# A change to a kernel

A Trainium2 kernel in Tile. Each change is traced through the code before it is run; then its result is given, and at the end why.

## The inputs

From the reference program:

~~~python
D_MODEL = 2048
BATCH = 1
SEQ = 256
DEPTH = 2
HEAD_DIM = 128
D_MIX = D_MODEL
N_HEADS_A = 10
N_HEADS_B = 6
N_HEADS_C = 8
N_HEADS_D = 8
IDX_HEADS = 16
IDX_DIM = 64
TOPK_MAX = 256
DILATED = ((128, 1), (512, 4), (2048, 16))
BLOCK = 128
ROPE_THETA = 10000.0
EPS = 1e-6
A_Q = N_HEADS_A * HEAD_DIM
IDX_Q = IDX_HEADS * IDX_DIM
B_W = N_HEADS_B * HEAD_DIM
C_W = N_HEADS_C * HEAD_DIM
D_W = N_HEADS_D * HEAD_DIM
SPLIT0 = (A_Q, HEAD_DIM, HEAD_DIM, IDX_Q, IDX_DIM, IDX_HEADS, B_W, B_W, B_W, D_MIX)
SPLIT1 = (C_W, C_W, C_W, D_W, D_W, D_W, N_HEADS_D, D_MIX)
IN0 = sum(SPLIT0)
IN1 = sum(SPLIT1)
kernel_name = 'hybrid_dsa_dilated_stickbreak_fox'
F32 = jnp.float32
_drawn_inputs = setup_inputs
def setup_inputs(seed: int = 0) -> dict:
    key = jax.random.key(seed)
    ks = jax.random.split(key, 10)
    nrm = jax.random.normal
    return {
        'x': nrm(ks[0], (BATCH, SEQ, D_MODEL), F32),
        'norm0': 1.0 + 0.02 * nrm(ks[1], (D_MODEL,), F32),
        'w_in0': nrm(ks[2], (D_MODEL, IN0), F32) * D_MODEL ** -0.5,
        'w_out0': nrm(ks[3], (D_MIX, D_MODEL), F32) * D_MIX ** -0.5,
        'norm1': 1.0 + 0.02 * nrm(ks[4], (D_MODEL,), F32),
        'w_in1': nrm(ks[5], (D_MODEL, IN1), F32) * D_MODEL ** -0.5,
        'b_f1': 2.0 + 0.5 * nrm(ks[6], (N_HEADS_D,), F32),
        'w_out1': nrm(ks[7], (D_MIX, D_MODEL), F32) * D_MIX ** -0.5,
        'norm_f': 1.0 + 0.02 * nrm(ks[8], (D_MODEL,), F32),
    }
def setup_inputs(seed=0):
    import zlib
    import numpy as np
    out = dict(_drawn_inputs(seed))
    spreads = {}
    factors = {'norm0': 3.924, 'norm1': 5.709, 'norm_f': 2.864}
    for name, (base, spread) in spreads.items():
        noise = np.random.default_rng([zlib.crc32(name.encode()), seed]).standard_normal(out[name].shape)
        drawn = base * np.exp(spread * noise) if base else spread * noise
        out[name] = __import__('jax').numpy.asarray(drawn.astype(out[name].dtype))
    for name, factor in factors.items():
        out[name] = (out[name] * factor).astype(out[name].dtype)
    return out
~~~

## The kernel

This version passes the check below.

~~~python
import numpy as np
import concourse.bass as bass
import concourse.tile as tile
from concourse import mybir
from concourse._compat import with_exitstack
F32 = mybir.dt.float32
BF16 = mybir.dt.bfloat16
F32R = mybir.dt.float32r
AF = mybir.ActivationFunctionType
OP = mybir.AluOpType
PSUM = bass.MemoryType.PSUM
P = 128
NT = 2
SEQ = 256
D = 2048
KT = D // P
HD = 128
HA, HB, HC, HDD = 10, 6, 8, 8
NI, DI = 16, 64
TOPK = 64
EPS = 1e-6
BIG = 1.0e30
O0 = np.cumsum([0, HA * HD, HD, HD, NI * DI, DI, NI, HB * HD, HB * HD, HB * HD]).tolist()
O1 = np.cumsum([0, HC * HD, HC * HD, HC * HD, HDD * HD, HDD * HD, HDD * HD, HDD]).tolist()
ORDER0 = ["B0", "K", "I0", "I1", "B1", "B2", "B3", "A0", "A2", "A4", "A6", "A8", "B4", "B5"]
ORDER1 = ["C0", "F1", "G1"] + [f"C{h}" for h in range(2, HC)] + [f"D{h}" for h in range(HDD)]
YPOS = {}
for _n in ORDER0:
    if _n[0] in "AB":
        for _j in range(2 if _n[0] == "A" else 1):
            YPOS[f"{_n[0]}{int(_n[1]) + _j}"] = len(YPOS)
def _inter(base, dim):
    half = dim // 2
    r = np.empty(dim, np.int64)
    r[0::2] = base + np.arange(half)
    r[1::2] = base + half + np.arange(half)
    return r
def _run_of(base, h):
    return np.arange(base + h * HD, base + (h + 1) * HD)
def _cols0(n):
    qa, ka, va, iq, ik, iw, qb, kb, vb, g = O0
    h = int(n[1:] or 0)
    if n == "K":
        p = [_inter(ka, HD), _run_of(va, 0), _inter(ik, DI), np.arange(iw, iw + NI)]
    elif n[0] == "I":
        p = [_inter(iq + (8 * h + i) * DI, DI) for i in range(8)]
    elif n[0] == "B":
        p = [_inter(qb + h * HD, HD), _inter(kb + h * HD, HD), _run_of(vb, h), _run_of(g, HA + h)]
    else:
        p = [_inter(qa + h * HD, HD), _inter(qa + (h + 1) * HD, HD), _run_of(g, h), _run_of(g, h + 1)]
    return np.concatenate(p)
def _cols1(n):
    qc, kc, vc, qd, kd, vd, fl, g = O1
    h = int(n[1:])
    if n[0] == "F":
        p = [_run_of(qc, h), _run_of(kc, h), np.arange(fl, fl + HDD)]
    elif n[0] == "G":
        p = [_run_of(vc, h), _run_of(g, h)]
    elif n[0] == "C":
        p = [_run_of(qc, h), _run_of(kc, h), _run_of(vc, h), _run_of(g, h)]
    else:
        p = [_run_of(qd, h), _run_of(kd, h), _run_of(vd, h), _run_of(g, HC + h)]
    return np.concatenate(p)
FIRST = (1, 1, 2, 2, 2, 2, 2, 2, 2)
REST = (4, 4, 4, 4)
def _plan(widths, first):
    out, off = [], 0
    for i, w in enumerate(widths):
        pc, kt = [], 0
        for n in (FIRST if (first and i == 0) else REST):
            pc.append((off, kt, n))
            off += P * n * w
            kt += n
        out.append((w, pc))
    return out
def _tile_w(w, cols, plan):
    parts = []
    for c, (_, pc) in zip(cols, plan):
        wc = w[:, c]
        for _, kt, n in pc:
            parts.append(wc[kt * P:(kt + n) * P].reshape(n, P, -1).transpose(1, 0, 2).reshape(-1))
    return np.ascontiguousarray(np.concatenate(parts))
C0 = [_cols0(n) for n in ORDER0]
C1 = [_cols1(n) for n in ORDER1]
CO = [np.arange(i * 512, (i + 1) * 512) for i in range(4)]
PL0 = _plan([len(c) for c in C0], True)
PL1 = _plan([len(c) for c in C1], False)
PLO = _plan([512] * 4, False)
ROWS0 = np.concatenate([_run_of(0, int(n[1]) + (HA if n[0] == "B" else 0)) for n in YPOS])
CW = 1792
RW = 1280
def _consts():
    q = np.arange(P)[:, None]
    k = np.arange(P)[None, :]
    f = np.float32
    tri = (q <= k).astype(f)
    one = np.ones((P, P), f)
    ntri = -(q >= k).astype(f)
    caus = np.where(k <= q, 0.0, BIG).astype(f)
    nmask = np.concatenate([caus, np.zeros((P, P), f), caus], 1)
    def dil(d):
        c = (d >= 0) & (d <= 128)
        c = c.astype(np.int64) + ((d >= 0) & (d % 4 == 0)) + ((d >= 0) & (d % 16 == 0))
        return np.where(c > 0, -np.log(np.maximum(c, 1).astype(np.float64)), BIG).astype(f)
    bmask = np.concatenate([dil(q - k), dil(q + P - np.arange(SEQ)[None, :])], 1)
    sm = np.where(q < k, 0.0, -BIG).astype(f)
    smask = np.concatenate([sm, sm, np.zeros((P, P), f)], 1)
    return np.ascontiguousarray(np.concatenate([np.eye(P, dtype=f), tri, one, ntri, -one, nmask, bmask, smask], 1))
def _rope():
    f = np.float32
    pos = np.arange(SEQ).astype(f)
    def tab(dim):
        half = dim // 2
        inv = (f(10000.0) ** (-np.arange(half, dtype=f) / f(half))).astype(f)
        ang = pos[:, None] * inv[None, :]
        c, s = np.cos(ang).astype(f), np.sin(ang).astype(f)
        return np.repeat(c, 2, 1), np.stack([-s, s], -1).reshape(SEQ, dim)
    c, s = tab(HD)
    sc = f(-(HD ** -0.5))
    t = np.concatenate([c * sc, c, s * sc, s], 1).astype(f)
    ci, si = tab(DI)
    t = np.concatenate([t, ci, si], 1)
    return np.ascontiguousarray(t.reshape(NT, P, -1).transpose(1, 0, 2).reshape(P, -1))
@with_exitstack
def trunk(ctx, tc, x, xT, g1, w0, wo0, w1, wo1, bf, gf, consts, rope, out):
    nc = tc.nc
    cp = ctx.enter_context(tc.tile_pool(name="cp", bufs=1))
    wp = ctx.enter_context(tc.tile_pool(name="wp", bufs=3))
    hp = ctx.enter_context(tc.tile_pool(name="hp", bufs=2))
    dr = ctx.enter_context(tc.tile_pool(name="dr", bufs=1, space=bass.MemoryType.DRAM))
    pj = ctx.enter_context(tc.tile_pool(name="pj", bufs=2, space=PSUM))
    pa = ctx.enter_context(tc.tile_pool(name="pa", bufs=2, space=PSUM))
    ctx.enter_context(tc.manual_schedule())
    cons = cp.tile([P, CW], F32, name="cons")
    rt = cp.tile([P, NT, RW // 2], F32, name="rt")
    xs = cp.tile([P, NT, D], F32, name="xs")
    x0 = hp.tile([P, KT + SEQ], F32, name="x0", tag="u2", bufs=1)
    g0 = x0[:, 0:KT]
    gn1 = cp.tile([P, KT], F32, name="gn1")
    bfs = cp.tile([P, HDD], F32, name="bfs")
    ident = cons[:, 0:128]
    tri1 = cons[:, 128:384]
    tri = cons[:, 128:256]
    ones = cons[:, 256:384]
    ntri = cons[:, 384:512]
    nones = cons[:, 512:640]
    nmask = cons[:, 640:1024]
    bmask = cons[:, 1024:1408]
    smask = cons[:, 1408:1792]
    xh = cp.tile([P, KT, SEQ], F32R, name="xh")
    xl = cp.tile([P, KT, SEQ], F32R, name="xl")
    yh = cp.tile([P, KT, SEQ], F32R, name="yh")
    yl = cp.tile([P, KT, SEQ], F32R, name="yl")
    ss = cp.tile([P, 3, NT, 5], F32, name="ss")
    rstd = cp.tile([P, 3, NT], F32, name="rstd")
    mhalf = cp.tile([P, NT], F32, name="mhalf")
    nc.vector.memset(ss, 0.0)
    one1 = cp.tile([P, 1], F32, name="one1")
    hr0 = cp.tile([P, NT], F32, name="hr0")
    rr = cp.tile([P, 2, NT], F32, name="rr")
    nr1 = cp.tile([P, NT], F32, name="nr1")
    vA = hp.tile([P, NT, P], F32, name="vA", tag="vt", bufs=1)
    kA = cp.tile([P, SEQ], F32, name="kA")
    ikh = cp.tile([P, 2, SEQ], F32R, name="ikh")
    ikl = cp.tile([P, 2, SEQ], F32R, name="ikl")
    iw = cp.tile([P, NT, NI], F32, name="iw")
    score = cp.tile([P, 384], F32, name="score")
    nbA = score
    logf = cp.tile([P, NT, HDD], F32, name="logf")
    cq = cp.tile([P, NT, HDD], F32, name="cq")
    cT = cp.tile([HDD, SEQ], F32, name="cT")
    cTd = dr.tile([HDD, SEQ], F32, name="cTd")
    r0, r1, r2 = rstd[:, 0, :], rstd[:, 1, :], rstd[:, 2, :]
    BLK = ((0, slice(0, P)), (1, slice(P, 384)))
    jobs = [(w0, PL0[i], n, 0) for i, n in enumerate(ORDER0)]
    jobs += [(wo0, PLO[i], f"P{i}", 1) for i in range(4)]
    jobs += [(w1, PL1[i], n, 0) for i, n in enumerate(ORDER1)]
    jobs += [(wo1, PLO[i], f"Q{i}", 1) for i in range(4)]
    pieces, halves = [], []
    for ji, (wd, (w, pc), _, _) in enumerate(jobs):
        for off, kt0, n in pc:
            for j0 in range(0, n, 2):
                halves.append((ji, len(pieces), kt0 + j0, j0, min(2, n - j0)))
            pieces.append((wd, off, n, w))
    raws, parts = {}, {}
    st = {"load": 0, "split": 0}
    def load():
        i = st["load"]
        if i == len(pieces):
            return
        st["load"] += 1
        wd, off, n, w = pieces[i]
        if i < len(FIRST):
            load_xT(sum(FIRST[:i]))
        if n == 1:
            raws[i] = hp.tile([P, n * w], F32, name="raw", tag="rl")
        else:
            raws[i] = wp.tile([P, n * w], F32, name="raw", tag="raw")
        nc.sync.dma_start(raws[i], wd[off:off + P * n * w].rearrange("(p f) -> p f", p=P))
        if i == len(FIRST):
            nc.sync.dma_start(rt.rearrange("p a b -> p (a b)"), rope)
        if i == len(FIRST) + 1:
            nc.sync.dma_start(cons, consts)
    def split(upto):
        while st["split"] < min(upto, len(halves)):
            i = st["split"]
            st["split"] += 1
            ji, pi, kt, j0, m = halves[i]
            w = pieces[pi][3]
            if jobs[ji][2] == "Q3" and kt < 8:
                hi = xh.rearrange("p a b -> p (a b)")[:, kt * w:(kt + m) * w]
                lo = xl.rearrange("p a b -> p (a b)")[:, kt * w:(kt + m) * w]
            else:
                hi = wp.tile([P, m * w], F32R, name="whi", tag="whi", bufs=4)
                lo = wp.tile([P, m * w], F32R, name="wlo", tag="wlo", bufs=4)
            if ji == 0:
                feed0(kt, m)
            rw = raws[pi][:, j0 * w:(j0 + m) * w]
            nc.scalar.activation(hi, rw, AF.Copy)
            nc.vector.tensor_tensor(lo, rw, hi.bitcast(F32), op=OP.subtract)
            parts[i] = (hi, lo)
            if i + 1 == len(halves) or halves[i + 1][1] != pi:
                load()
    side = []
    clock = {"t": 0.0}
    def start(g):
        n = next(g, None)
        if n is not None:
            side.append([g, n])
    def advance(by):
        for e in list(side):
            e[1] -= by
            if e[1] <= 0:
                try:
                    e[1] = next(e[0])
                except StopIteration:
                    side.remove(e)
    def tick(w):
        clock["t"] += w / 512
        if clock["t"] >= 0.99:
            clock["t"] -= 1.0
            advance(1)
    AHEAD = 3
    hidx = [0]
    def product(o, a, b, wh, wl, kt):
        nc.tensor.matmul(o, a, wh, start=(kt == 0), stop=False)
        nc.tensor.matmul(o, a, wl, start=False, stop=False)
        nc.tensor.matmul(o, b, wh, start=False, stop=(kt == KT - 1))
    def project(ji):
        _, (w, _), name, which = jobs[ji]
        ah, al = (yh, yl) if which else (xh, xl)
        ps = [pj.tile([P, 512], F32, name=f"pj{th}", tag=f"pj{th}") for th in range(NT)]
        mine = [i for i in range(hidx[0], len(halves)) if halves[i][0] == ji]
        hidx[0] = mine[-1] + 1
        def kts(i, ths, cs=slice(0, w)):
            _, _, kt0, _, m = halves[i]
            hi, lo = parts[i]
            for j in range(m):
                kt = kt0 + j
                for th in ths:
                    t = slice(th * P, (th + 1) * P)
                    product(ps[th][:, cs], ah[:, kt, t], al[:, kt, t], hi[:, j * w:(j + 1) * w][:, cs],
                            lo[:, j * w:(j + 1) * w][:, cs], kt)
                tick(w * len(ths) / 2)
        if name == "Q3":
            for i in mine:
                split(i + 1 + AHEAD)
                kts(i, (0,))
            finish(ps, 0)
            for c2 in range(2):
                if c2:
                    ps[1] = pj.tile([P, 512], F32, name="pj1", tag="pj1")
                for i in mine:
                    kts(i, (1,), slice(c2 * 256, (c2 + 1) * 256))
                tail(ps, c2)
            finish(ps, 1)
            return ps
        for i in mine:
            split(i + 1 + AHEAD)
            kts(i, (0, 1))
        return ps
    def rotate(dst, src, cos, sin, r, m):
        n = r * m
        t1 = hp.tile([P, 512], F32, name="rot1", tag="rt1")
        t2 = hp.tile([P, 512], F32, name="rot2", tag="rt2")
        pair = lambda a: a.rearrange("p (r m two) -> p r m two", r=r, two=2)
        wide = lambda a: a.rearrange("p (r m) -> p r m", r=r)
        cb = cos.unsqueeze(1).to_broadcast([P, r, m]) if r > 1 else wide(cos)
        sb = sin.rearrange("p (m two) -> p m two", two=2).unsqueeze(1)
        sb = sb.to_broadcast([P, r, m // 2, 2]) if r > 1 else pair(sin)
        nc.vector.tensor_tensor(wide(t1[:, 0:n]), wide(src), cb, op=OP.mult)
        nc.vector.tensor_tensor(pair(t2[:, 0:n]), pair(src)[:, :, :, ::-1], sb, op=OP.mult)
        nc.gpsimd.tensor_tensor(dst, t1[:, 0:n], t2[:, 0:n], op=OP.add)
    def turn(srcs):
        pt = pa.tile([P, 512], F32, name="tp", tag="tp", bufs=2)
        for i, s in enumerate(srcs):
            nc.tensor.transpose(pt[:, i * P:(i + 1) * P], s, ident)
        return pt
    def qk_turned(qk):
        pt = turn([qk[:, 0:P], qk[:, 256:384], qk[:, P:256], qk[:, 384:512]])
        qkT = hp.tile([P, 512], F32, name="qkT", tag="qkT")
        nc.scalar.activation(qkT, pt, AF.Copy)
        return qkT
    def weigh_out(pT, vs, u, sc, kt):
        po = pa.tile([P, SEQ], F32, name="o", tag="o", bufs=1)
        nc.tensor.matmul(po[:, 0:P], pT[0], vs[0], start=True, stop=True)
        nc.tensor.matmul(po[:, P:SEQ], pT[1], vs[0], start=True, stop=False)
        nc.tensor.matmul(po[:, P:SEQ], pT[2], vs[1], start=False, stop=True)
        y = hp.tile([P, SEQ], F32, name="y", tag="y", bufs=2)
        for th in range(NT):
            t = slice(th * P, (th + 1) * P)
            nc.vector.scalar_tensor_tensor(y[:, t], po[:, t], sc[:, th:th + 1], u[:, t], op0=OP.mult, op1=OP.mult)
        yield 2 if kt == KT - 1 else 3
        pt = turn([y[:, 0:P], y[:, P:SEQ]])
        nc.scalar.activation(yh[:, kt, :], pt[:, 0:SEQ], AF.Copy)
        nc.vector.tensor_tensor(yl[:, kt, :], pt[:, 0:SEQ], yh[:, kt, :].bitcast(F32), op=OP.subtract)
    def softmax_head(qT, kT, nb, vs, u, rs, kt):
        pS = pa.tile([P, 384], F32, name="s", tag="s", bufs=1)
        nc.tensor.matmul(pS[:, 0:P], qT[:, 0:P], kT[:, 0:P], start=True, stop=True)
        nc.tensor.matmul(pS[:, P:384], qT[:, P:SEQ], kT[:, 0:SEQ], start=True, stop=True)
        sn = hp.tile([P, 384], F32, name="sn", tag="sn", bufs=2)
        nm = hp.tile([P, NT], F32, name="nm", tag="nm", bufs=2)
        pr = hp.tile([P, 384], F32, name="pr", tag="pr", bufs=2)
        l = hp.tile([P, NT], F32, name="l", tag="l", bufs=2)
        for th, s in BLK:
            nc.vector.tensor_tensor_reduce(sn[:, s], pS[:, s], nb[:, s], op0=OP.add, op1=OP.min, scale=1.0,
                                           scalar=3.0e38, accum_out=nm[:, th:th + 1])
            nc.scalar.activation(pr[:, s], sn[:, s], AF.Exp, scale=-1.0, bias=nm[:, th:th + 1],
                                 accum_out=l[:, th:th + 1])
        yield 3
        pt = turn([pr[:, 0:P], pr[:, P:SEQ], pr[:, SEQ:384]])
        pT = hp.tile([P, 384], F32, name="pT", tag="pT", bufs=2)
        nc.scalar.activation(pT, pt[:, 0:384], AF.Copy)
        sc = hp.tile([P, NT], F32, name="sc", tag="sc", bufs=2)
        nc.vector.reciprocal(sc, l)
        nc.vector.tensor_tensor(sc, sc, rs, op=OP.mult)
        yield 2
        yield from weigh_out([pT[:, i * P:(i + 1) * P] for i in range(3)], vs, u, sc, kt)
    def sumsq(i, th, c):
        j = hp.tile([P, 512], F32, name="sq", tag="rt1")
        nc.scalar.activation(j, xs[:, th, c * 512:(c + 1) * 512], AF.Square, accum_out=ss[:, i, th, c:c + 1])
    def norm(i, ths=slice(0, NT)):
        r = rstd[:, i, ths]
        nc.vector.tensor_reduce(r, ss[:, i, ths, :], axis=mybir.AxisListType.X, op=OP.add)
        nc.vector.tensor_scalar(r, r, 1.0 / D, EPS, op0=OP.mult, op1=OP.add)
        nc.gpsimd.tensor_tensor(r, r, mhalf[:, ths], op=OP.pow)
    xst, psq = {}, []
    xsum = hp.tile([P, 2, SEQ], F32, name="xsum", tag="rt2")
    def load_xT(kt):
        if kt == 0:
            nc.sync.dma_start(x0, xT[:, 0:KT + SEQ])
            return
        lo, n = kt, 3 if kt == 1 else 2
        if kt == 1:
            xst["a"] = hp.tile([P, 3, SEQ], F32, name="xst", tag="ih", bufs=1)
            t, i = xst["a"], 0
        elif kt in (4, 6):
            if kt == 4:
                xst["b"] = hp.tile([P, 4, SEQ], F32, name="xst", tag="il", bufs=1)
            t, i = xst["b"], kt - 4
        elif kt >= 8:
            t, i = hp.tile([P, 2, SEQ], F32, name="xst", tag=("qk", "qkT")[(kt - 8) // 4]), 0
        else:
            return
        nc.sync.dma_start(t[:, i:i + n, :].rearrange("p a b -> p (a b)"), xT[:, KT + lo * SEQ:KT + (lo + n) * SEQ])
        for j in range(n):
            xst[kt + j] = (t, i + j)
    def xcols(kt, m):
        if kt == 0:
            return x0[:, KT:].unsqueeze(1)
        t, i = xst[kt]
        return t[:, i:i + m, :]
    def feed0(kt, m):
        for k in range(kt, kt + m):
            a = xcols(k, 1)[:, 0, :]
            if k == 0:
                nc.vector.tensor_scalar(xh[:, k, :], a, g0[:, k:k + 1], None, op0=OP.mult)
            else:
                nc.scalar.activation(xh[:, k, :], a, AF.Copy, scale=g0[:, k:k + 1])
            nc.vector.scalar_tensor_tensor(xl[:, k, :], a, g0[:, k:k + 1], xh[:, k, :].bitcast(F32),
                                           op0=OP.mult, op1=OP.subtract)
        for k in (kt,):
            to = xsum[:, k % 2:k % 2 + m, :]
            if k < 2:
                nc.gpsimd.tensor_tensor(to, xcols(k, m), xcols(k, m), op=OP.mult)
                continue
            sq = hp.tile([P, m, SEQ], F32, name="xsq", tag="rt1")
            nc.gpsimd.tensor_tensor(sq, xcols(k, m), xcols(k, m), op=OP.mult)
            nc.gpsimd.tensor_tensor(to, to, sq, op=OP.add)
    def norm0():
        yield 4
        for th in range(NT):
            psq.append(pa.tile([P, 1], F32, name="ssq", tag=("s", "o")[th], bufs=1))
            for j in range(2):
                nc.tensor.matmul(psq[th], xsum[:, j, th * P:(th + 1) * P], one1, start=(j == 0), stop=(j == 1))
        for th in range(NT):
            nc.vector.tensor_scalar(r0[:, th:th + 1], psq[th], 1.0 / D, EPS, op0=OP.mult, op1=OP.add)
        nc.gpsimd.tensor_tensor(r0, r0, mhalf, op=OP.pow)
        for th in range(NT):
            nc.vector.tensor_scalar(rt[:, th, :], rt[:, th, :], r0[:, th:th + 1], None, op0=OP.mult)
        nc.vector.tensor_scalar(hr0, r0, 0.5, None, op0=OP.mult)
    def head_b(ps, h):
        qk = hp.tile([P, 512], F32, name="qk", tag="qk")
        v = hp.tile([P, NT, P], F32, name="v", tag="v")
        u = hp.tile([P, SEQ], F32, name="u", tag="u")
        tg = hp.tile([P, SEQ], F32, name="tg", tag="tg")
        for th in range(NT):
            t = slice(th * P, (th + 1) * P)
            rotate(qk[:, th * 256:(th + 1) * 256], ps[th][:, 0:256], rt[:, th, 0:256], rt[:, th, 256:512], 1, 256)
            nc.scalar.activation(tg[:, t], ps[th][:, 384:512], AF.Tanh, scale=hr0[:, th:th + 1])
            nc.scalar.activation(v[:, th], ps[th][:, 256:384], AF.Copy, scale=r0[:, th:th + 1])
        for th in range(NT):
            t = slice(th * P, (th + 1) * P)
            nc.vector.scalar_tensor_tensor(u[:, t], tg[:, t], 1.0, ps[th][:, 384:512], op0=OP.add, op1=OP.mult)
        yield 4
        qkT = qk_turned(qk)
        yield 2
        yield from softmax_head(qkT[:, 0:256], qkT[:, 256:512], bmask, [v[:, 0], v[:, 1]], u, hr0, YPOS[f"B{h}"])
    def keys_a(ps):
        kr = hp.tile([P, 512], F32, name="kr", tag="qk")
        for th in range(NT):
            rotate(kr[:, th * P:(th + 1) * P], ps[th][:, 0:P], rt[:, th, P:2 * P], rt[:, th, 3 * P:4 * P], 1, P)
            o = 256 + th * P
            rotate(kr[:, o:o + DI], ps[th][:, 256:320], rt[:, th, 512:576], rt[:, th, 576:640], 1, DI)
            nc.gpsimd.tensor_copy(kr[:, o + DI:o + P], kr[:, o:o + DI])
            nc.scalar.activation(vA[:, th, :], ps[th][:, P:2 * P], AF.Copy, scale=r0[:, th:th + 1])
            nc.vector.tensor_scalar(iw[:, th, :], ps[th][:, 320:336], r0[:, th:th + 1], None, op0=OP.mult)
        yield 4
        pt = turn([kr[:, i * P:(i + 1) * P] for i in range(4)])
        nc.scalar.activation(kA, pt[:, 0:256], AF.Copy)
        for j in range(2):
            d = slice(j * DI, (j + 1) * DI)
            nc.scalar.activation(ikh[d, j], pt[d, 256:512], AF.Copy)
            nc.vector.tensor_tensor(ikl[d, j], pt[d, 256:512], ikh[d, j].bitcast(F32), op=OP.subtract)
    def index(ps, c):
        qr = [hp.tile([P, 512], F32, name="iqr", tag="qk") for _ in range(NT)]
        ih = hp.tile([P, NT, 512], F32R, name="ih", tag="ih", bufs=1)
        il = hp.tile([P, NT, 512], F32R, name="il", tag="il", bufs=1)
        for th in range(NT):
            rotate(qr[th], ps[th], rt[:, th, 512:576], rt[:, th, 576:640], 8, DI)
        yield 3
        for th in range(NT):
            pt = turn([qr[th][:, i * P:(i + 1) * P] for i in range(4)])
            nc.scalar.activation(ih[:, th], pt, AF.Copy)
            nc.vector.tensor_tensor(il[:, th], pt, ih[:, th].bitcast(F32), op=OP.subtract)
            yield 2
        for h2 in range(4):
            for th, s in BLK:
                n = P * (th + 1)
                pS = pa.tile([P, 512], F32, name="s", tag="s", bufs=1)
                o = pS[:, 0:2 * n].rearrange("p (a b) -> p a b", a=2)
                a = slice(h2 * P, (h2 + 1) * P)
                nc.tensor.matmul(o, ih[:, th, a], ikh[:, :, 0:n], start=True, stop=False)
                nc.tensor.matmul(o, ih[:, th, a], ikl[:, :, 0:n], start=False, stop=False)
                nc.tensor.matmul(o, il[:, th, a], ikh[:, :, 0:n], start=False, stop=True)
                rl = hp.tile([P, 512], F32, name="rl", tag="rl")
                nc.scalar.activation(rl[:, 0:2 * n], pS[:, 0:2 * n], AF.Relu, scale=DI ** -0.5 * NI ** -0.5)
                for j in range(2):
                    h = 8 * c + 2 * h2 + j
                    first = h == 0
                    nc.vector.scalar_tensor_tensor(score[:, s], rl[:, j * n:(j + 1) * n], iw[:, th, h:h + 1],
                                                   nmask[:, s] if first else score[:, s],
                                                   op0=OP.mult, op1=OP.subtract if first else OP.add)
                yield 1
    def best():
        for r in range(TOPK // 8):
            for th, s in BLK:
                m8 = hp.tile([P, 8], F32, name="m8", tag="m8")
                nc.vector.max(m8, score[:, s])
                nc.vector.match_replace(score[:, s], m8, score[:, s], -3.0e38)
                yield 2
        nc.vector.tensor_scalar(nbA, score, -2.0e38, BIG, op0=OP.is_gt, op1=OP.mult)
        nc.vector.tensor_tensor(nbA, nbA, nmask, op=OP.max)
    def both(a, b):
        yield from a
        yield from b
    def heads_a(ps, h):
        qk = hp.tile([P, 512], F32, name="qk", tag="qk")
        u = hp.tile([P, 2, NT, P], F32, name="u2", tag="u2", bufs=1)
        for th in range(NT):
            rotate(qk[:, th * 256:(th + 1) * 256], ps[th][:, 0:256], rt[:, th, 0:P], rt[:, th, 256:384], 2, P)
            tg = hp.tile([P, 256], F32, name="tg", tag="tg")
            nc.scalar.activation(tg, ps[th][:, 256:512], AF.Tanh, scale=hr0[:, th:th + 1])
            nc.vector.scalar_tensor_tensor(u[:, :, th, :], tg.rearrange("p (a b) -> p a b", a=2), 1.0,
                                           ps[th][:, 256:512].rearrange("p (a b) -> p a b", a=2),
                                           op0=OP.add, op1=OP.mult)
        yield 4
        qkT = qk_turned(qk)
        yield 2
        hs = [softmax_head(qkT[:, j * 256:(j + 1) * 256], kA, nbA, [vA[:, 0], vA[:, 1]],
                           u[:, j].rearrange("p a b -> p (a b)"), hr0, YPOS[f"A{h + j}"]) for j in range(2)]
        start(delay(hs[1], 2))
        yield from hs[0]
    def delay(g, n):
        yield n
        yield from g
    def residual(ps, i, c, ths=(0, 1)):
        for th in ths:
            s = xs[:, th, c * 512:(c + 1) * 512]
            nc.vector.tensor_tensor(s, ps[th], s, op=OP.add)
            sumsq(i, th, c)
            if i == 2 and c < 3:
                nc.gpsimd.tensor_tensor(s, s, gb[c // 2][:, (c % 2) * 512:(c % 2 + 1) * 512], op=OP.mult)
    def feed1(ps, c):
        residual(ps, 1, c)
        yield 2
        for k2 in range(c * 4, c * 4 + 4, 2):
            pt = pa.tile([P, 2, SEQ], F32, name="tp", tag="tp", bufs=2)
            for j in range(2):
                for th in range(NT):
                    nc.tensor.transpose(pt[:, j, th * P:(th + 1) * P], xs[:, th, (k2 + j) * P:(k2 + j + 1) * P], ident)
            for j in range(2):
                kt = k2 + j
                gs = gn1[:, kt:kt + 1]
                nc.scalar.activation(xh[:, kt, :], pt[:, j, :], AF.Copy, scale=gs)
                nc.vector.scalar_tensor_tensor(xl[:, kt, :], pt[:, j, :], gs, xh[:, kt, :].bitcast(F32),
                                               op0=OP.mult, op1=OP.subtract)
            yield 1
        if c == 3:
            norm(1)
            nc.vector.tensor_scalar(rr[:, 0], r1, HD ** -0.5, None, op0=OP.mult)
            nc.vector.tensor_scalar(rr[:, 1], r1, -(HD ** -0.5), None, op0=OP.mult)
            nc.vector.tensor_scalar(nr1, r1, -1.0, None, op0=OP.mult)
    def scaled_qk(ps, sgn):
        qk = hp.tile([P, 512], F32, name="qk", tag="qk")
        for th in range(NT):
            nc.scalar.activation(qk[:, th * 256:th * 256 + P], ps[th][:, 0:P], AF.Copy, scale=rr[:, sgn, th:th + 1])
            nc.vector.tensor_scalar(qk[:, th * 256 + P:(th + 1) * 256], ps[th][:, P:256], r1[:, th:th + 1], None,
                                    op0=OP.mult)
        return qk
    def vg1(ps, o):
        v = hp.tile([P, NT, P], F32, name="v", tag="v")
        u = hp.tile([P, SEQ], F32, name="u", tag="u")
        e = hp.tile([P, SEQ], F32, name="e", tag="tg")
        for th in range(NT):
            t = slice(th * P, (th + 1) * P)
            nc.scalar.activation(e[:, t], ps[th][:, o + P:o + 256], AF.Exp, scale=nr1[:, th:th + 1])
            nc.scalar.activation(v[:, th], ps[th][:, o:o + P], AF.Copy, scale=r1[:, th:th + 1])
        nc.vector.tensor_scalar(e, e, 1.0, 3.0e38, op0=OP.add, op1=OP.min)
        nc.vector.reciprocal(e, e)
        for th in range(NT):
            t = slice(th * P, (th + 1) * P)
            nc.vector.tensor_tensor(u[:, t], ps[th][:, o + P:o + 256], e[:, t], op=OP.mult)
        return v, u
    def forget(ps):
        z = hp.tile([P, NT, HDD], F32, name="fz", tag="fz", bufs=1)
        e = hp.tile([P, NT, HDD], F32, name="fe", tag="fe", bufs=1)
        flat = lambda t: t.rearrange("p a b -> p (a b)")
        for th in range(NT):
            nc.vector.scalar_tensor_tensor(z[:, th], ps[th][:, 256:264], r1[:, th:th + 1], bfs,
                                           op0=OP.mult, op1=OP.add)
        nc.scalar.activation(e, z, AF.Abs)
        nc.scalar.activation(e, e, AF.Exp, scale=-1.0)
        nc.scalar.activation(e, e, AF.Ln, bias=1.0)
        nc.vector.scalar_tensor_tensor(flat(logf), flat(z), 0.0, flat(e), op0=OP.min, op1=OP.subtract)
        yield 5
        pc = pa.tile([P, 512], F32, name="s", tag="s", bufs=1)
        nc.tensor.matmul(pc[:, 0:HDD], tri, logf[:, 0], start=True, stop=True)
        nc.tensor.matmul(pc[:, HDD:2 * HDD], ones, logf[:, 0], start=True, stop=False)
        nc.tensor.matmul(pc[:, HDD:2 * HDD], tri, logf[:, 1], start=False, stop=True)
        nc.tensor.matmul(pc[0:HDD, 256:512], logf[:, 0], tri1, start=True, stop=False)
        nc.tensor.matmul(pc[0:HDD, 384:512], logf[:, 1], tri, start=False, stop=True)
        nc.vector.tensor_copy(flat(cq), pc[:, 0:2 * HDD])
        nc.vector.tensor_copy(cT, pc[0:HDD, 256:512])
        nc.gpsimd.dma_start(cTd, cT)
    def forget_bias(h):
        cb = hp.tile([P, SEQ], F32, name="cb", tag="rl")
        nc.gpsimd.dma_start(cb, cTd[h:h + 1, :].to_broadcast([P, SEQ]))
        nb = hp.tile([P, 384], F32, name="nb", tag="nb")
        yield 6
        nc.vector.scalar_tensor_tensor(nb[:, 0:P], cb[:, 0:P], cq[:, 0, h:h + 1], nmask[:, 0:P],
                                       op0=OP.subtract, op1=OP.add)
        nc.vector.scalar_tensor_tensor(nb[:, P:384], cb, cq[:, 1, h:h + 1], nmask[:, P:384],
                                       op0=OP.subtract, op1=OP.add)
        biases[h] = nb
    biases = {}
    def stick_head(qkT, v, u, kt):
        qT, kT = qkT[:, 0:256], qkT[:, 256:512]
        pZ = pa.tile([P, 384], F32, name="s", tag="s", bufs=1)
        nc.tensor.matmul(pZ[:, P:384], kT[:, 0:P], qT, start=True, stop=True)
        nc.tensor.matmul(pZ[:, 0:P], kT[:, P:256], qT[:, P:256], start=True, stop=True)
        z = hp.tile([P, 384], F32, name="z", tag="sn")
        nc.vector.tensor_tensor(z, pZ, smask, op=OP.add)
        sp = hp.tile([P, 384], F32, name="sp", tag="pr")
        nc.scalar.activation(sp, z, AF.Abs)
        nc.scalar.activation(sp, sp, AF.Exp, scale=-1.0)
        nc.scalar.activation(sp, sp, AF.Ln, bias=1.0)
        nc.vector.scalar_tensor_tensor(sp, z, 0.0, sp, op0=OP.max, op1=OP.add)
        hi, lo = sph[:, P:512], spl[:, P:512]
        nc.scalar.activation(hi, sp, AF.Copy)
        nc.vector.tensor_tensor(lo, sp, hi.bitcast(F32), op=OP.subtract)
        yield 5
        pW = pa.tile([P, 384], F32, name="s", tag="s", bufs=1)
        nc.tensor.matmul(pW, tris[0], hi, start=True, stop=False)
        nc.tensor.matmul(pW, tris[0], lo, start=False, stop=False)
        nc.tensor.matmul(pW[:, P:384], tris[1], sph[:, 0:256], start=False, stop=False)
        nc.tensor.matmul(pW[:, P:384], tris[1], spl[:, 0:256], start=False, stop=True)
        w = hp.tile([P, 384], F32, name="wT", tag="pT")
        nc.vector.tensor_tensor(w, pW, z, op=OP.add)
        nc.scalar.activation(w, w, AF.Exp)
        yield 3
        yield from weigh_out([w[:, P:256], w[:, 256:384], w[:, 0:P]], [v[:, 0], v[:, 1]], u, r1, kt)
    def head_c(ps, h):
        qk = scaled_qk(ps, 0)
        v, u = vg1(ps, 256)
        yield 2
        qkT = qk_turned(qk)
        yield 2
        yield from stick_head(qkT, v, u, h)
    def head_cf(ps, qk):
        v, u = vg1(ps, 0)
        yield 2
        qkT = qk_turned(qk)
        yield 2
        yield from stick_head(qkT, v, u, 1)
    def head_d(ps, h):
        qk = scaled_qk(ps, 1)
        v, u = vg1(ps, 256)
        yield 2
        qkT = qk_turned(qk)
        yield 2
        yield from softmax_head(qkT[:, 0:256], qkT[:, 256:512], biases[h], [v[:, 0], v[:, 1]], u, r1, HC + h)
    def tail(ps, c2):
        s = xs[:, 1, 1536 + c2 * 256:1536 + (c2 + 1) * 256]
        nc.vector.tensor_tensor(s, ps[1][:, c2 * 256:(c2 + 1) * 256], s, op=OP.add)
        j = hp.tile([P, 512], F32, name="sq", tag="rt1")
        nc.scalar.activation(j[:, 0:256], s, AF.Square, accum_out=ss[:, 2, 1, 3 + c2:4 + c2])
    def finish(ps, th):
        if th == 0:
            residual(ps, 2, 3, (th,))
        norm(2, slice(th, th + 1))
        r = r2[:, th:th + 1]
        blk = lambda c: xs[:, th, c * 512:(c + 1) * 512]
        dst = lambda c: out[th * P:(th + 1) * P, c * 512:(c + 1) * 512]
        nc.vector.tensor_scalar(blk(0), blk(0), r, None, op0=OP.mult)
        nc.sync.dma_start(dst(0), blk(0))
        nc.scalar.activation(blk(1), blk(1), AF.Copy, scale=r)
        nc.scalar.dma_start(dst(1), blk(1))
        nc.vector.scalar_tensor_tensor(blk(3), blk(3), r, gb[1][:, 512:1024], op0=OP.mult, op1=OP.mult)
        nc.sync.dma_start(dst(3), blk(3))
        nc.scalar.activation(blk(2), blk(2), AF.Copy, scale=r)
        nc.sync.dma_start(dst(2), blk(2))
    warm = hp.tile([P, 512], BF16, name="warm", tag="u")
    nc.vector.memset(warm, 0.0)
    pw = pa.tile([P, 512], F32, name="s", tag="s", bufs=1)
    for _ in range(10):
        nc.tensor.matmul(pw, warm[:, 0:P], warm, start=True, stop=True)
    nc.vector.memset(mhalf, -0.5)
    nc.vector.memset(one1, 1.0)
    nc.scalar.activation(hr0, mhalf, AF.Copy)
    for _ in range(5):
        load()
    split(2)
    gb, held = [], None
    for ji, (_, _, name, _) in enumerate(jobs):
        ps = project(ji)
        k, h = name[0], int(name[1:] or 0)
        if name == "B0":
            nc.gpsimd.memset(ikh.bitcast(F32), 0.0)
            nc.gpsimd.memset(ikl.bitcast(F32), 0.0)
        if name == "I1":
            nc.gpsimd.dma_start(gn1, g1)
            nc.gpsimd.dma_start(bfs, bf)
            for th in range(NT):
                nc.gpsimd.dma_start(xs[:, th, :], x[th * P:(th + 1) * P, :])
        if name == "P0":
            sph = hp.tile([P, 512], F32R, name="sph", tag="ih", bufs=1)
            spl = hp.tile([P, 512], F32R, name="spl", tag="il", bufs=1)
            for t in (sph, spl):
                nc.gpsimd.memset(t[:, 0:P].bitcast(F32), 0.0)
            tt = hp.tile([P, 2, P], F32R, name="tris", tag="vt", bufs=1)
            nc.scalar.preload_act_table_set("natural_log_exp_and_others")
            tris = [tt[:, 0], tt[:, 1]]
            nc.scalar.activation(tris[0], ntri, AF.Copy)
            nc.scalar.activation(tris[1], nones, AF.Copy)
        if name == "D1":
            for c in range(2):
                gb.append(hp.tile([P, 1024], F32, name="gb", tag=("ih", "il")[c], bufs=1))
                nc.gpsimd.dma_start(gb[c], gf[:, c * 1024:(c + 1) * 1024])
        if name == "B0":
            start(both(norm0(), head_b(ps, 0)))
        elif k == "B":
            start(head_b(ps, h))
        elif k == "K":
            start(keys_a(ps))
        elif k == "I":
            start(both(index(ps, h), best()) if h else index(ps, h))
        elif k == "A":
            start(heads_a(ps, h))
        elif k == "P":
            start(feed1(ps, h))
        elif k == "F":
            held = scaled_qk(ps, 0)
            start(forget(ps))
        elif k == "G":
            start(head_cf(ps, held))
        elif k == "C":
            start(head_c(ps, h))
        elif k == "D":
            start(head_d(ps, h))
        elif k == "Q" and h < 3:
            residual(ps, 2, h)
        if name == "C7" or (k == "D" and h < HDD - 1):
            start(delay(forget_bias(h + 1 if k == "D" else 0), 1))
def kernel(x, norm0, w_in0, w_out0, norm1, w_in1, b_f1, w_out1, norm_f):
    import concourse.bacc as _bacc
    from concourse.bass_utils import run_bass_kernel_spmd as _run
    a = lambda t: np.ascontiguousarray(np.asarray(t))
    w0, wo0, w1, wo1 = (np.asarray(t) for t in (w_in0, w_out0, w_in1, w_out1))
    ins = [
        ("x", a(x).reshape(SEQ, D)),
        ("xT", np.concatenate([np.asarray(norm0).reshape(KT, P).T,
                               a(x).reshape(SEQ, KT, P).transpose(2, 1, 0).reshape(P, KT * SEQ)], axis=1)),
        ("norm1", a(np.asarray(norm1).reshape(KT, P).T)),
        ("w_in0", _tile_w(w0, C0, PL0)),
        ("w_out0", _tile_w(wo0[ROWS0], CO, PLO)),
        ("w_in1", _tile_w(w1, C1, PL1)),
        ("w_out1", _tile_w(wo1, CO, PLO)),
        ("b_f1", a(np.broadcast_to(np.asarray(b_f1)[None, :], (P, HDD)))),
        ("norm_f", a(np.broadcast_to(np.asarray(norm_f)[None, :], (P, D)))),
        ("consts", _consts()),
        ("rope", _rope()),
    ]
    nc = _bacc.Bacc("TRN2", target_bir_lowering=False, num_devices=1)
    arrays, aps = {}, []
    for name, v in ins:
        arrays[f"in_{name}_dram"] = v
        aps.append(nc.dram_tensor(f"in_{name}_dram", v.shape, mybir.dt.from_np(v.dtype), kind="ExternalInput").ap())
    aps.append(nc.dram_tensor("out_0_dram", (SEQ, D), F32, kind="ExternalOutput").ap())
    with tile.TileContext(nc) as tc:
        trunk(tc, *aps)
    r = _run(nc, [arrays], core_ids=[0])
    return r.results[0]["out_0_dram"].reshape(1, SEQ, D)
~~~

## The check

Each version is built for the chip and then run in the instruction-level simulator with its race detector on. The run must end, and the outputs must be finite and agree with the reference within bounds. A version can fail by a data race, a semaphore race, a deadlock, NaN or inf, wrong values, a read of memory that it has not written, or a refusal by the build. The simulator fills memory that was never written with NaN and refuses most reads of bytes that still belong to an earlier tile. Tile gives a tile its slot at its first write; tiles of one tag take their slots in the order in which the code first writes them, while other ready work may be reordered; a deadlock over slots is found when the kernel is built.

## Change 1, to the kernel above

~~~diff
--- before.py
+++ after.py
@@ -104,7 +104,7 @@
         return np.where(c > 0, -np.log(np.maximum(c, 1).astype(np.float64)), BIG).astype(f)
     bmask = np.concatenate([dil(q - k), dil(q + P - np.arange(SEQ)[None, :])], 1)
     sm = np.where(q < k, 0.0, -BIG).astype(f)
-    smask = np.concatenate([sm, sm, np.zeros((P, P), f)], 1)
+    smask = np.concatenate([sm, np.zeros((P, P), f), sm], 1)
     return np.ascontiguousarray(np.concatenate([np.eye(P, dtype=f), tri, one, ntri, -one, nmask, bmask, smask], 1))
 def _rope():
     f = np.float32
@@ -160,9 +160,11 @@
     rr = cp.tile([P, 2, NT], F32, name="rr")
     nr1 = cp.tile([P, NT], F32, name="nr1")
     vA = hp.tile([P, NT, P], F32, name="vA", tag="vt", bufs=1)
-    kA = cp.tile([P, SEQ], F32, name="kA")
-    ikh = cp.tile([P, 2, SEQ], F32R, name="ikh")
-    ikl = cp.tile([P, 2, SEQ], F32R, name="ikl")
+    kA = hp.tile([P, P], F32, name="kA", tag="kA", bufs=1)
+    kAh = hp.tile([P, SEQ], F32R, name="kAh", tag="kAh", bufs=1)
+    kAl = hp.tile([P, SEQ], F32R, name="kAl", tag="kAl", bufs=1)
+    ikh = hp.tile([P, 2, SEQ], F32R, name="ikh", tag="ikh", bufs=1)
+    ikl = hp.tile([P, 2, SEQ], F32R, name="ikl", tag="ikl", bufs=1)
     iw = cp.tile([P, NT, NI], F32, name="iw")
     score = cp.tile([P, 384], F32, name="score")
     nbA = score
@@ -296,11 +298,22 @@
         for i, s in enumerate(srcs):
             nc.tensor.transpose(pt[:, i * P:(i + 1) * P], s, ident)
         return pt
-    def qk_turned(qk):
-        pt = turn([qk[:, 0:P], qk[:, 256:384], qk[:, P:256], qk[:, 384:512]])
-        qkT = hp.tile([P, 512], F32, name="qkT", tag="qkT")
-        nc.scalar.activation(qkT, pt, AF.Copy)
-        return qkT
+    def qk_turned(srcs):
+        pt = turn(srcs)
+        f = hp.tile([P, 256], F32, name="qkf", tag="qkf", bufs=1)
+        hi = hp.tile([P, 384], F32R, name="qkh", tag="qkh", bufs=1)
+        lo = hp.tile([P, 384], F32R, name="qkl", tag="qkl", bufs=1)
+        nc.scalar.activation(hi, pt[:, P:512], AF.Copy)
+        nc.scalar.activation(f, pt[:, 0:256], AF.Copy)
+        nc.vector.tensor_tensor(lo, pt[:, P:512], hi.bitcast(F32), op=OP.subtract)
+        return f, hi, lo
+    def three(o, ah, al, bh, bl):
+        nc.tensor.matmul(o, ah, bh, start=True, stop=False)
+        nc.tensor.matmul(o, ah, bl, start=False, stop=False)
+        nc.tensor.matmul(o, al, bh, start=False, stop=True)
+    def qk_of(t):
+        f, hi, lo = t
+        return f[:, 0:P], f[:, P:256], hi[:, 256:384], lo[:, 256:384], hi[:, 0:256], lo[:, 0:256]
     def weigh_out(pT, vs, u, sc, kt):
         po = pa.tile([P, SEQ], F32, name="o", tag="o", bufs=1)
         nc.tensor.matmul(po[:, 0:P], pT[0], vs[0], start=True, stop=True)
@@ -314,10 +327,11 @@
         pt = turn([y[:, 0:P], y[:, P:SEQ]])
         nc.scalar.activation(yh[:, kt, :], pt[:, 0:SEQ], AF.Copy)
         nc.vector.tensor_tensor(yl[:, kt, :], pt[:, 0:SEQ], yh[:, kt, :].bitcast(F32), op=OP.subtract)
-    def softmax_head(qT, kT, nb, vs, u, rs, kt):
+    def softmax_head(qk, nb, vs, u, rs, kt):
+        q0, k0, q1h, q1l, kh, kl = qk
         pS = pa.tile([P, 384], F32, name="s", tag="s", bufs=1)
-        nc.tensor.matmul(pS[:, 0:P], qT[:, 0:P], kT[:, 0:P], start=True, stop=True)
-        nc.tensor.matmul(pS[:, P:384], qT[:, P:SEQ], kT[:, 0:SEQ], start=True, stop=True)
+        nc.tensor.matmul(pS[:, 0:P], q0, k0, start=True, stop=True)
+        three(pS[:, P:384], q1h, q1l, kh, kl)
         sn = hp.tile([P, 384], F32, name="sn", tag="sn", bufs=2)
         nm = hp.tile([P, NT], F32, name="nm", tag="nm", bufs=2)
         pr = hp.tile([P, 384], F32, name="pr", tag="pr", bufs=2)
@@ -359,7 +373,7 @@
                 xst["b"] = hp.tile([P, 4, SEQ], F32, name="xst", tag="il", bufs=1)
             t, i = xst["b"], kt - 4
         elif kt >= 8:
-            t, i = hp.tile([P, 2, SEQ], F32, name="xst", tag=("qk", "qkT")[(kt - 8) // 4]), 0
+            t, i = hp.tile([P, 2, SEQ], F32, name="xst", tag=("qk", "rl")[(kt - 8) // 4]), 0
         else:
             return
         nc.sync.dma_start(t[:, i:i + n, :].rearrange("p a b -> p (a b)"), xT[:, KT + lo * SEQ:KT + (lo + n) * SEQ])
@@ -413,9 +427,9 @@
             t = slice(th * P, (th + 1) * P)
             nc.vector.scalar_tensor_tensor(u[:, t], tg[:, t], 1.0, ps[th][:, 384:512], op0=OP.add, op1=OP.mult)
         yield 4
-        qkT = qk_turned(qk)
-        yield 2
-        yield from softmax_head(qkT[:, 0:256], qkT[:, 256:512], bmask, [v[:, 0], v[:, 1]], u, hr0, YPOS[f"B{h}"])
+        t = qk_turned([qk[:, 0:P], qk[:, P:256], qk[:, 384:512], qk[:, 256:384]])
+        yield 2
+        yield from softmax_head(qk_of(t), bmask, [v[:, 0], v[:, 1]], u, hr0, YPOS[f"B{h}"])
     def keys_a(ps):
         kr = hp.tile([P, 512], F32, name="kr", tag="qk")
         for th in range(NT):
@@ -427,7 +441,9 @@
             nc.vector.tensor_scalar(iw[:, th, :], ps[th][:, 320:336], r0[:, th:th + 1], None, op0=OP.mult)
         yield 4
         pt = turn([kr[:, i * P:(i + 1) * P] for i in range(4)])
-        nc.scalar.activation(kA, pt[:, 0:256], AF.Copy)
+        nc.scalar.activation(kA, pt[:, 0:P], AF.Copy)
+        nc.scalar.activation(kAh, pt[:, 0:256], AF.Copy)
+        nc.vector.tensor_tensor(kAl, pt[:, 0:256], kAh.bitcast(F32), op=OP.subtract)
         for j in range(2):
             d = slice(j * DI, (j + 1) * DI)
             nc.scalar.activation(ikh[d, j], pt[d, 256:512], AF.Copy)
@@ -485,9 +501,16 @@
                                            ps[th][:, 256:512].rearrange("p (a b) -> p a b", a=2),
                                            op0=OP.add, op1=OP.mult)
         yield 4
-        qkT = qk_turned(qk)
-        yield 2
-        hs = [softmax_head(qkT[:, j * 256:(j + 1) * 256], kA, nbA, [vA[:, 0], vA[:, 1]],
+        pt = turn([qk[:, 0:P], qk[:, P:256], qk[:, 256:384], qk[:, 384:512]])
+        f = hp.tile([P, 256], F32, name="qqf", tag="qkf", bufs=1)
+        hi = hp.tile([P, 256], F32R, name="qqh", tag="qkh", bufs=1)
+        lo = hp.tile([P, 256], F32R, name="qql", tag="qkl", bufs=1)
+        nc.scalar.activation(hi, pt[:, 256:512], AF.Copy)
+        nc.scalar.activation(f, pt[:, 0:256], AF.Copy)
+        nc.vector.tensor_tensor(lo, pt[:, 256:512], hi.bitcast(F32), op=OP.subtract)
+        yield 2
+        js = [slice(j * P, (j + 1) * P) for j in range(2)]
+        hs = [softmax_head((f[:, js[j]], kA, hi[:, js[j]], lo[:, js[j]], kAh, kAl), nbA, [vA[:, 0], vA[:, 1]],
                            u[:, j].rearrange("p a b -> p (a b)"), hr0, YPOS[f"A{h + j}"]) for j in range(2)]
         start(delay(hs[1], 2))
         yield from hs[0]
@@ -566,7 +589,7 @@
     def forget_bias(h):
         cb = hp.tile([P, SEQ], F32, name="cb", tag="rl")
         nc.gpsimd.dma_start(cb, cTd[h:h + 1, :].to_broadcast([P, SEQ]))
-        nb = hp.tile([P, 384], F32, name="nb", tag="nb")
+        nb = hp.tile([P, 384], F32, name="nb", tag=("ikh", "ikl")[h % 2], bufs=1)
         yield 6
         nc.vector.scalar_tensor_tensor(nb[:, 0:P], cb[:, 0:P], cq[:, 0, h:h + 1], nmask[:, 0:P],
                                        op0=OP.subtract, op1=OP.add)
@@ -574,11 +597,11 @@
                                        op0=OP.subtract, op1=OP.add)
         biases[h] = nb
     biases = {}
-    def stick_head(qkT, v, u, kt):
-        qT, kT = qkT[:, 0:256], qkT[:, 256:512]
+    def stick_head(qk, v, u, kt):
+        k1, q1, k0h, k0l, qh, ql = qk
         pZ = pa.tile([P, 384], F32, name="s", tag="s", bufs=1)
-        nc.tensor.matmul(pZ[:, P:384], kT[:, 0:P], qT, start=True, stop=True)
-        nc.tensor.matmul(pZ[:, 0:P], kT[:, P:256], qT[:, P:256], start=True, stop=True)
+        nc.tensor.matmul(pZ[:, 0:P], k1, q1, start=True, stop=True)
+        three(pZ[:, P:384], k0h, k0l, qh, ql)
         z = hp.tile([P, 384], F32, name="z", tag="sn")
         nc.vector.tensor_tensor(z, pZ, smask, op=OP.add)
         sp = hp.tile([P, 384], F32, name="sp", tag="pr")
@@ -593,33 +616,33 @@
         pW = pa.tile([P, 384], F32, name="s", tag="s", bufs=1)
         nc.tensor.matmul(pW, tris[0], hi, start=True, stop=False)
         nc.tensor.matmul(pW, tris[0], lo, start=False, stop=False)
-        nc.tensor.matmul(pW[:, P:384], tris[1], sph[:, 0:256], start=False, stop=False)
-        nc.tensor.matmul(pW[:, P:384], tris[1], spl[:, 0:256], start=False, stop=True)
+        nc.tensor.matmul(pW[:, 0:256], tris[1], sph[:, 0:256], start=False, stop=False)
+        nc.tensor.matmul(pW[:, 0:256], tris[1], spl[:, 0:256], start=False, stop=True)
         w = hp.tile([P, 384], F32, name="wT", tag="pT")
         nc.vector.tensor_tensor(w, pW, z, op=OP.add)
         nc.scalar.activation(w, w, AF.Exp)
         yield 3
-        yield from weigh_out([w[:, P:256], w[:, 256:384], w[:, 0:P]], [v[:, 0], v[:, 1]], u, r1, kt)
+        yield from weigh_out([w[:, 256:384], w[:, P:256], w[:, 0:P]], [v[:, 0], v[:, 1]], u, r1, kt)
     def head_c(ps, h):
         qk = scaled_qk(ps, 0)
         v, u = vg1(ps, 256)
         yield 2
-        qkT = qk_turned(qk)
-        yield 2
-        yield from stick_head(qkT, v, u, h)
+        t = qk_turned([qk[:, 384:512], qk[:, 256:384], qk[:, 0:P], qk[:, P:256]])
+        yield 2
+        yield from stick_head(qk_of(t), v, u, h)
     def head_cf(ps, qk):
         v, u = vg1(ps, 0)
         yield 2
-        qkT = qk_turned(qk)
-        yield 2
-        yield from stick_head(qkT, v, u, 1)
+        t = qk_turned([qk[:, 384:512], qk[:, 256:384], qk[:, 0:P], qk[:, P:256]])
+        yield 2
+        yield from stick_head(qk_of(t), v, u, 1)
     def head_d(ps, h):
         qk = scaled_qk(ps, 1)
         v, u = vg1(ps, 256)
         yield 2
-        qkT = qk_turned(qk)
-        yield 2
-        yield from softmax_head(qkT[:, 0:256], qkT[:, 256:512], biases[h], [v[:, 0], v[:, 1]], u, r1, HC + h)
+        t = qk_turned([qk[:, 0:P], qk[:, P:256], qk[:, 384:512], qk[:, 256:384]])
+        yield 2
+        yield from softmax_head(qk_of(t), biases[h], [v[:, 0], v[:, 1]], u, r1, HC + h)
     def tail(ps, c2):
         s = xs[:, 1, 1536 + c2 * 256:1536 + (c2 + 1) * 256]
         nc.vector.tensor_tensor(s, ps[1][:, c2 * 256:(c2 + 1) * 256], s, op=OP.add)
~~~

### Trace

1. The diff, hunk by hunk.
- `smask` blocks become `[sm, 0, sm]`.
- `kA` shrinks to `[P, P]`; new F32R `kAh`, `kAl`; `ikh`, `ikl` move to `hp`, each a tag with one slot.
- `qk_turned` yields `f`, `hi`, `lo` on tags `qkf`, `qkh`, `qkl`, one slot each; new `three`, `qk_of`.
- `softmax_head` fills `pS[:, P:384]` with `three`.
- `load_xT`: `xst` for kt 12 and 14 moves from tag `qkT` to `rl` (two slots).
- `head_b`, `heads_a`: new transpose orders and splits; `keys_a`: new splits.
- `forget_bias`: `nb` moves to tags `ikh`/`ikl`.
- `stick_head`: operands, `pW[:, 0:256]`, `weigh_out` order.
- `head_c`, `head_cf`, `head_d`: new orders.

2. Does tag `rl` have slots for four tiles during start-up? `FIRST = (1, 1, 2, ...)`, and `load` puts pieces with `n == 1` on `rl`: `raws[0]` and `raws[1]` take both slots. `load_xT(sum(FIRST[:i]))` gives kt 0, 1, 2, 4, 6, 8, 10, 12, 14 for i = 0..8, so kt 12 comes at i = 7 and kt 14 at i = 8. Five loads run first; `split(2)` reads `raws[0]`, `raws[1]` and issues loads 5 and 6. `project(0)` calls `split(4)`, whose halves 2 and 3 issue loads 7 and 8. The readers of `raws[0]`, `raws[1]` (`activation(hi, rw, AF.Copy)`, `tensor_tensor(lo, ...)`) stand earlier in the code and need only loads 0 and 1. The next `rl` tile is in `index`, long after `feed0(14, 2)`. No cycle forms.

3. Softmax layout. `qk` holds q0 at 0:128, k0 at 128:256, q1 at 256:384, k1 at 384:512. `head_b` and `head_d` turn `[q0, k0, k1, q1]`. Then `f = [q0, k0]` and `hi = pt[:, P:512] = [k0, k1, q1]`. `qk_of` returns q0, k0, `hi[:, 256:384]` = q1 and `hi[:, 0:256]` = [k0, k1]. `pS[:, P:384]` is q1 against keys 0..255, the layout `bmask` and `nmask` expect.

4. Accumulation bits in `pS` and `pZ`. The first matmul writes 0:128 with `start=True, stop=True`. `three` starts again on 128:384. The Trainium skill, PSUM — Partial Sum Buffer, states that a starting matmul clears the bits of the bank, not the data. Columns 0:128 keep their finished result, and the two later matmuls add only on 128:384, whose bits the start just set. 256 fp32 columns at byte 512 end at byte 1536, inside the bank.

5. `heads_a`. `rotate(..., 2, P)` puts heads h, h+1 of token tile th at `th*256`, so `pt = [qh t0, qh+1 t0, qh t1, qh+1 t1]`. `f[:, js[j]]` is tile 0 of head h+j and `hi[:, js[j]]` is tile 1 of it. `kA = pt[:, 0:P]` in `keys_a` is key tile 0; `kAh`, `kAl` cover 0:256. Job K writes all three before job A0 reads them. Indices match.

6. Stick layout. The turn is `[k1, q1, q0, k0]`, so `f = [k1, q1]` and `hi = [q1, q0, k0]`. `qk_of` gives k1, q1, k0 (256:384) and [q1, q0]. `pZ` is [k1q1, k0q1, k0q0]. The diagonal blocks are the first and last, which `[sm, 0, sm]` masks; k0q1 is unmasked.
`sph[:, 0:P]` is zeroed at P0 and `hi = sph[:, P:512]`, so `sph[:, 0:256]` = [0, sp of k1q1]. Added onto `pW[:, 0:256]`, the column sum of k1q1 lands on 128:256, the k0q1 block, which needs it, and zero lands on k1q1. The bits there were set by `matmul(pW, tris[0], hi, start=True)` over all 384 columns, so these add. `weigh_out` wants [k0q0, k0q1, k1q1] and gets `w[:, 256:384]`, `w[:, P:256]`, `w[:, 0:P]`. Correct. The last matmul with `stop=True` covers 256 of 384 columns, as many as before, on another range; the PSUM page says the last flag has no effect on the chip.

7. Single slots `qkf`, `qkh`, `qkl`: does a head write them before the previous head has read them in program order? A 512-wide job gives 16 ticks. A head starts after its job ends, turns at +4 (B, A) or +2 (C, D) and reads two ticks later. For `heads_a` the turn is at +4, `hs[0]` reads at +6, `hs[1]` at +8; the next A turns at +20. B0 runs `norm0` first: at +4 it enters `head_b`, turns at +8, reads at +10; K adds 336/512 per kt, about 10 ticks, and B1 comes after I0 and I1.
The short jobs are F1 (width 264) and G1 (width 256), about 8 ticks each. C0 turns at +2 and reads at +4, inside F1. `head_cf` starts after G1, turns at +2, reads at +4 inside C2; `head_c(2)` starts 16 ticks after it. Each tile is fully read before its successor's first write.

8. `nb` on `ikh`/`ikl`. The slot holds 2×256×4 = 2048 bytes; `nb` needs 1536. The last reader of `ikh`, `ikl` is `index(ps, 1)` in layer 0. `forget_bias(0)` starts after C7 and writes at +1+6 = +7, inside D0's projection, on `ikh`. After D0, `head_d(0)` reads `biases[0]` at +4 and `forget_bias(1)` writes `ikl` at +7. After D1, `head_d(1)` reads at +4 and `nb` 2 takes `ikh` at +7, which head 0 left 19 ticks earlier. After D6, `nb` 7 goes to `ikl`; D7 reads it at +4. Both writes cover 0:128 and 128:384, everything read. `ikh` itself is still first written by the `memset` at B0, before `keys_a`.

9. SBUF bytes per partition. Removed: `qkT` 2×2048 = 4096, `nb` 2×1536 = 3072, `kA` 1024; 8192 in all. Added: `qkf` 1024, `qkh` 1536, `qkl` 1536, `kA` 512, `kAh` 1024, `kAl` 1024; 6656. `ikh`, `ikl` only move, and `rl` stays at 2048. Use falls by 1536 bytes. PSUM tags are unchanged.

10. Legality of new operands. In `three` both operands are F32R in SBUF, written as F32R by `activation(..., AF.Copy)` and `tensor_tensor`; the stationary is 128 columns and the moving 256. `lo` takes one PSUM input, `pt`, and `hi.bitcast(F32)` from SBUF, both at partition 0. ScalarE and VectorE both read `pt`: `lo` depends on `hi`, but `activation(f, pt[:, 0:256])` could overlap `lo` on the same bank. Tile serialises two engines on one bank of a tile, which orders that pair; the same holds for `kA`, `kAh`, `kAl`.

11. Accuracy. `three` forms ah·bh + ah·bl + al·bh and drops only al·bl, a product of two rounding remainders. The large norm factors sharpen the scores, yet the dropped term is second order in the F32R rounding error. A top-k flip is not affected, since `index` is unchanged.

12. Weighing. No fault was found: layouts, masks, bits and slots agree. The riskiest new access is the single-slot `qkh` read by the delayed second A head, closed by `start(delay(hs[1], 2))`, which places the read at +8, before the next turn at +20. Next is `xst` on `rl`, closed by `split(2)` preceding loads 7 and 8. The version should pass.

Verdict before the run: it passes the check (chance of passing: 85 in 100).

### Result

The version passed the check.

## Why change 1 passed

A near version deadlocked:

~~~text
DeadlockException: Deadlock detected!
Tile xsq_203 (needed by I-204, InstTensorTensor from kernel.py::402) is waiting for a slot of tag 'rt1' of pool 'hp' (bufs=2); all of that tag's slots are held by xst_172, xst_187.
Tile raw_376 (needed by I-377, InstDMACopy from kernel.py::201) is waiting for a slot of tag 'raw' (without tag= or offset=, a tile's tag is its name) of pool 'wp' (bufs=3); all of that tag's slots are held by raw_279, raw_304, raw_338.
If the tiles on a line above must be live at the same time, raise bufs= for their tag or give some of them another tag.
  line 753, in kernel: with tile.TileContext(nc) as tc:
~~~

From that version to this one:

~~~diff
--- before.py
+++ after.py
@@ -374,5 +374,5 @@
             t, i = xst["b"], kt - 4
         elif kt >= 8:
-            t, i = hp.tile([P, 2, SEQ], F32, name="xst", tag=("qk", "rt1")[(kt - 8) // 4]), 0
+            t, i = hp.tile([P, 2, SEQ], F32, name="xst", tag=("qk", "rl")[(kt - 8) // 4]), 0
         else:
             return
~~~

The fragile place is the tag that replaces `qkT` for the `xst` tiles of kt 12 and 14 in `load_xT`. The rule comes from the message: a tag has `bufs` slots, and tiles live together beyond that count deadlock the build.

In the near version both tiles took `rt1` (two slots), issued by `split(4)` at loads 7 and 8; these are the only `xst` tiles on that tag, so they are `xst_172` and `xst_187`. `feed0` also puts `sq` on `rt1` for every `k >= 2`. The named `xsq_203` waits for a slot, and each `xst` is freed only after its last reader, `nc.gpsimd.tensor_tensor(sq, xcols(k, m), xcols(k, m), ...)` for kt 12 or 14, which itself needs an `rt1` slot and is first written after the earlier `sq` tiles. The `raw` line is likely a consequence of the stalled `split`. The build gave no program, so nothing was run.

Here the line reads `tag=("qk", "rl")[(kt - 8) // 4]`. The earlier holders of `rl` are `raws[0]` and `raws[1]`, whose readers are issued by `split(2)` and need no `rl` slot. `sq` keeps both `rt1` slots, and the next `rl` tile comes in `index`. The pass is a simulator result; the F32R products on a chip are not run.

The trace in hindsight. The forecast was right. Step 2 decided it: it placed the readers of `raws[0]` and `raws[1]` before loads 7 and 8 and found no other `rl` tile until `index`. Step 12 ranked this second, behind `qkh`; the near run shows the tag was the risk that broke.

The count of 19 ticks in step 8 is right: head 0 reads at +4 after D0 and `nb` 2 writes at 16+7 = +23, so 19 holds.

Steps 10 and 11 rested on unprinted builder rules for F32R and an unstated rounding size; the pass shows that the build accepts these operands and that the simulator's values stay within bounds.

To carry over. When a tile is moved to borrow another tag, list every tile of that tag first written before its last read, and check that none of its own readers needs a slot of the same tag, or stands in its engine's order behind an instruction that needs one, once all `bufs` slots are held.
